# A change to a kernel

A Trainium2 kernel in Tile for eight cores. Each change is traced through the code before it is run; then its result is given, and at the end why.

## The inputs

From the reference program:

~~~python
D_MODEL = 1024
BATCH = 1
SEQ = 256
DEPTH = 4
GRID_W = 64
CTX_LEN = 256
N_MIXERS = 3
N_HEADS = 16
HEAD_DIM = D_MODEL // N_HEADS
WIN_H = 8
WIN_W = 16
CONV_W = 3
POOL_WINDOWS = (2, 4, 8, 16)
N_POOL_GROUPS = len(POOL_WINDOWS)
POOL_GC = D_MODEL // N_POOL_GROUPS
D_FF = ((8 * D_MODEL // 3 + 255) // 256) * 256
N_MOD = 6
EPS = 1e-6
N_LAYERS_A = (DEPTH + 2) // 3
N_LAYERS_B = (DEPTH + 1) // 3
N_LAYERS_C = DEPTH // 3
kernel_name = "hybrid_natten_shortconv_pool_dit"
_drawn_inputs = setup_float32
def setup_float32(seed: int = 0) -> dict:
    key = jax.random.key(0)
    ks = jax.random.split(key, 20)
    D, F = D_MODEL, D_FF
    f32 = jnp.float32
    def nrm(k, shape, s):
        return jax.random.normal(k, shape, f32) * s
    return {
        "x": nrm(ks[0], (BATCH, SEQ, D), 1.0),
        "c": nrm(ks[1], (BATCH, D), 1.0),
        "ctx": nrm(ks[2], (BATCH, CTX_LEN, D), 1.0),
        "c_ctx": nrm(ks[3], (D,), 1.0),
        "adaln_w": nrm(ks[4], (DEPTH, D, N_MOD * D), 0.5 * D ** -0.5),
        "adaln_b": nrm(ks[5], (DEPTH, N_MOD * D), 0.02),
        "norm_mix_g": 1.0 + nrm(ks[6], (DEPTH, D), 0.05),
        "norm_ffn_g": 1.0 + nrm(ks[7], (DEPTH, D), 0.05),
        "ffn_w1": nrm(ks[8], (DEPTH, D, F), D ** -0.5),
        "ffn_w3": nrm(ks[9], (DEPTH, D, F), D ** -0.5),
        "ffn_w2": nrm(ks[10], (DEPTH, F, D), F ** -0.5),
        "na_w_qkv": nrm(ks[11], (N_LAYERS_A, D, 3 * D), D ** -0.5),
        "na_w_o": nrm(ks[12], (N_LAYERS_A, D, D), D ** -0.5),
        "na_rpb": nrm(ks[13], (N_LAYERS_A, N_HEADS, 2 * WIN_H - 1, 2 * WIN_W - 1), 0.2),
        "sc_w_in": nrm(ks[14], (N_LAYERS_B, D, 3 * D), D ** -0.5),
        "sc_conv_w": nrm(ks[15], (N_LAYERS_B, CONV_W, D), CONV_W ** -0.5),
        "sc_w_out": nrm(ks[16], (N_LAYERS_B, D, D), D ** -0.5),
        "pool_w": nrm(ks[17], (N_LAYERS_C, N_POOL_GROUPS, POOL_GC, POOL_GC), POOL_GC ** -0.5),
        "pool_scale": 1.0 + nrm(ks[18], (N_LAYERS_C, D), 0.1),
        "final_g": 1.0 + nrm(ks[19], (D,), 0.05),
    }
def setup_float32(seed=0):
    import zlib
    import numpy as np
    out = dict(_drawn_inputs(seed))
    spreads = {}
    factors = {'na_rpb': 8.0}
    for name, (base, spread) in spreads.items():
        noise = np.random.default_rng([zlib.crc32(name.encode()), seed]).standard_normal(out[name].shape)
        drawn = base * np.exp(spread * noise) if base else spread * noise
        out[name] = __import__('jax').numpy.asarray(drawn.astype(out[name].dtype))
    for name, factor in factors.items():
        out[name] = (out[name] * factor).astype(out[name].dtype)
    return out
def setup_inputs():
    return {k: jnp.asarray(v).astype(jnp.bfloat16) for k, v in setup_float32(0).items()}
~~~

## The kernel

This version passes the check below.

~~~python
from concourse import mybir
import concourse.bass as bass
BF = mybir.dt.bfloat16
F32 = mybir.dt.float32
AL = mybir.AluOpType
AF = mybir.ActivationFunctionType
AX = mybir.AxisListType
GROUP = [list(range(8))]
S8 = ("core_a", "core_b", "hbm")
EPS = 1e-6
T = 256
WINDOW = 5
NB = {"x": 2, "c": 2, "x0": 1, "x1": 1}
def home(s, t):
    return (s, t) if len(s) == 1 else ("x", int(s[1]))
def si_of(s):
    return 0 if s[0] == "x" else 1
def shifts(t):
    return 2 if t == 0 else 0
def input_shard_spec():
    return {
        "x": (None, None, S8),
        "c": (None, S8),
        "ctx": (None, None, S8),
        "c_ctx": (S8,),
        "adaln_w": (None, S8, None),
        "norm_mix_g": (None, S8),
        "norm_ffn_g": (None, S8),
        "ffn_w1": (None, None, S8),
        "ffn_w3": (None, None, S8),
        "ffn_w2": (None, S8, None),
        "na_w_o": (None, None, S8),
        "na_rpb": (None, S8, None, None),
        "sc_conv_w": (None, None, S8),
        "sc_w_out": (None, None, S8),
        "pool_w": (None, ("core_a", "core_b"), None, "hbm"),
        "pool_scale": (None, S8),
        "final_g": (S8,),
    }
def chain(a, b):
    yield from a
    return (yield from b)
def both(*gens):
    out, live = [None] * len(gens), list(enumerate(gens))
    while live:
        for i, g in list(live):
            try:
                next(g)
            except StopIteration as e:
                out[i] = e.value
                live.remove((i, g))
                continue
            yield
    return out
class K:
    def __init__(self, tc, ins, outs, pools):
        self.tc, self.nc, self.ins, self.outs = tc, tc.nc, ins, outs
        self.cst, self.wt, self.ex, self.ac, self.ps = pools
        self.n = 0
        self.cc, self.sems, self.wq, self.open = {}, {}, [], None
    def psum(self, shape, tag, dtype=F32):
        self.n += 1
        return self.ps.tile(shape, dtype, name=f"{tag}_{self.n}", tag=tag, bufs={"mm": 4, "big": 2, "msc": 2}[tag])
    def act(self, shape, tag, dtype=F32, bufs=None):
        self.n += 1
        kw = {} if bufs is None else {"bufs": bufs}
        return self.ac.tile(shape, dtype, name=f"{tag}_{self.n}", tag=tag, **kw)
    def raw(self, t):
        return t[:].bitcast(mybir.dt.int32)
    def chan(self, stream, outs, ring=None):
        self.shut(True)
        outs = list(outs)
        block = self.tc.collective(replica_groups=GROUP, shared_outs=[t[:] for t in outs], sems=ring or len(outs), stream=stream)
        cc = block.__enter__()
        self.open = stream, block, cc, outs
        self.cc[stream] = cc
        self.sems[stream] = list(cc.sems)[-len(outs):]
    def shut(self, wait):
        if self.open:
            _, block, cc, outs = self.open
            if wait:
                cc.wait_entry_barrier(synchronizes=[t[:] for t in outs])
            block.__exit__(None, None, None)
            self.open = None
    def exch(self, out, src, pattern, kind, stream):
        self.send(self.cc[stream], out, src, pattern, kind, stream)
        if self.open and self.open[0] == stream:
            self.shut(False)
    def send(self, cc, out, src, pattern, kind, stream):
        r = self.sems[stream].pop(0)
        inc = cc.remote_dma_broadcast_einops(self.raw(out), self.raw(src), remote_sem=r, **{kind: pattern})
        cc.wait_inc(r, inc, acquire=[out[:]])
    def gbuf(self, kind, s, t):
        self.n += 1
        w = 128 if kind in ("Go", "Z") else 130 + shifts(t)
        hs, ht = home(s, t)
        tag = "G2" if kind == "Gf" else kind
        return self.ex.tile([128, 8, w], BF, name=f"{kind}{s}_{self.n}", tag=f"{tag}{ht}_{hs}", bufs=2 if tag in ("Gm", "G2") else 1)
    def wdma(self, out, in_):
        i = self.nc.sync.dma_start(out=out, in_=in_)
        if len(self.wq) >= WINDOW:
            self.tc.add_manual_dep(i.ins, self.wq[-WINDOW].ins.name,
                                   mybir.DependencyInfo(mybir.DependencyClass.Sync, mybir.DependencyReason.DATA), reason="window")
        self.wq.append(i)
    def setup(self):
        nc, ins, cst = self.nc, self.ins, self.cst
        self.pid = nc.sync.partition_id()
        pid = self.pid
        V = cst.tile([28, 128], BF, name="vecs")
        self.adw = {}
        cT = cst.tile([128, 2], BF, name="cT")
        self.xl = {s: cst.tile([128, 2, 128], BF, name=f"xl_{s}") for s in "cx"}
        q = nc.sync
        nc.scalar.dma_start(out=cT[:, 0:1], in_=ins["c"][0:1, :].rearrange("o p -> p o"))
        q.dma_start(out=cT[:, 1:2], in_=ins["c_ctx"][:].unsqueeze(1))
        self.load_adaln(0, 0, 2)
        q.dma_start(out=self.xl["c"][:], in_=ins["ctx"][0].rearrange("(t p) f -> p t f", p=128))
        q.dma_start(out=V[0:4, :], in_=ins["norm_mix_g"][:, :])
        q.dma_start(
            out=V[4:28, :],
            in_=ins["adaln_b"][:, :].rearrange("l (j c) -> (l j) c", j=6)[:, bass.ds(pid * 128, 128)],
        )
        self.W["qkv0"] = self.load_cols("wqkv0", ins["na_w_qkv"][0], 4, (1,))
        q.dma_start(out=self.xl["x"][:], in_=ins["x"][0].rearrange("(t p) f -> p t f", p=128))
        V2 = cst.tile([9, 128], BF, name="vecs2")
        q.dma_start(out=V2[0:4, :], in_=ins["norm_ffn_g"][:, :])
        q.dma_start(out=V2[4:5, :], in_=ins["final_g"][:].unsqueeze(0))
        q.dma_start(out=V2[5:8, :], in_=ins["sc_conv_w"][0])
        q.dma_start(out=V2[8:9, :], in_=ins["pool_scale"][0:1, :])
        self.V2 = V2
        self.W["qkv0"].update(self.load_cols("wqkv0", ins["na_w_qkv"][0], 4, (0, 2)))
        idf = cst.tile([128, 128], F32, name="idf")
        nc.gpsimd.memset(idf[:], 0.0)
        nc.gpsimd.affine_select(out=idf[:], in_=idf[:], compare_op=AL.not_equal, fill=1.0, base=0,
                                pattern=[[-1, 128]], channel_multiplier=1)
        hot = cst.tile([128, 1], F32, name="hot")
        nc.vector.memset(hot[:], 0.0)
        nc.scalar.activation(hot[:], hot[:], AF.Tanh)
        idb = cst.tile([128, 128], BF, name="idb")
        nc.vector.tensor_copy(idb[:], idf[:])
        self.hotw = cst.tile([128, 512], BF, name="hotw")
        nc.vector.memset(self.hotw[:], 0.25)
        self.mhalf = cst.tile([128, 2], F32, name="mhalf")
        nc.gpsimd.memset(self.mhalf[:], -0.5)
        ones = cst.tile([128, 1], BF, name="ones")
        nc.vector.memset(ones[:], 1.0)
        self.idf, self.idb, self.ones = idf, idb, ones
        th = cst.tile([128, 2], F32, name="cth")
        nc.scalar.activation(th[:], cT[:], AF.Tanh, scale=0.5)
        hc = cst.tile([128, 2], F32, name="chalf")
        nc.vector.tensor_scalar(hc[:], cT[:], 0.5, None, AL.mult)
        sc = cst.tile([128, 2], BF, name="silu_c")
        nc.vector.scalar_tensor_tensor(sc[:], th[:], 1.0, hc[:], AL.add, AL.mult)
        self.sc = sc
        self.pool_consts()
        self.pool_scalars()
        self.xT = {}
        self.V = V
    def residual_in(self, s):
        nc = self.nc
        pt = self.psum([128, 2, 128], "msc", BF)
        for t in range(2):
            nc.tensor.transpose(pt[:, t, :], self.xl[s][:, t, :], self.idb[:])
        yield
        for t in range(2):
            xt = self.act([128, 128], f"xT{t}_{s}", bufs=3)
            nc.vector.tensor_copy(xt[:], pt[:, t, :])
            self.xT[s, t] = xt[:]
            yield
    def vectors(self, V, n):
        nc, cst = self.nc, self.cst
        vps = self.psum([128, n], "msc", BF)
        nc.tensor.transpose(vps[:], V[:, :], self.idb[0:n, 0:n])
        yield
        VT = cst.tile([128, n], F32, name=f"VT{n}")
        nc.vector.tensor_copy(VT[:], vps[:])
        return VT
    def vec2(self):
        self.VT2 = yield from self.vectors(self.V2, 9)
        yield
        self.taps = self.cst.tile([128, 3, 128], BF, name="taps")
        for i in range(3):
            self.nc.vector.tensor_scalar(self.taps[:, i, :], self.idb[:], self.VT2[:, 5 + i:6 + i], None, AL.mult)
        yield
    def load_adaln(self, l, a, b):
        d = self.adw.setdefault(l, {})
        for j in range(a, b):
            d[j] = self.wt.tile([128, 1024], BF, name=f"adw{l}_{j}", tag="adw", bufs=8)
            n = 1024 if (l, j) < (0, 2) else 512
            for h in range(1024 // n):
                self.wdma(d[j][:, h * n:(h + 1) * n], self.ins["adaln_w"][l, :, j * 1024 + h * n:j * 1024 + (h + 1) * n])
    def adaln(self, l, j0, j1):
        nc, n, adw = self.nc, (j1 - j0) * 2, self.adw[l]
        ps = self.psum([128, 8, n], "msc")
        for c in range(8):
            for j in range(j0, j1):
                nc.tensor.matmul(ps[:, c, (j - j0) * 2:(j - j0) * 2 + 2], lhsT=adw[j][:, c * 128:(c + 1) * 128],
                                 rhs=self.sc[:], start=True, stop=True)
        yield
        snd = self.ex.tile([128, 8, n], F32, name=f"mods{l}_{j0}")
        nc.vector.tensor_copy(snd[:], ps[:])
        rcv = self.modr[(l, j0)]
        self.exch(rcv, snd, "R p S f -> S p R f", "rearrange", "m")
        yield
        if (l, j0) == (0, 0):
            self.VT = yield from self.vectors(self.V, 28)
            yield
    def adaln_recv(self, l, j0, j1):
        nc, rcv, M = self.nc, self.modr[(l, j0)], self.M[l]
        nc.vector.tensor_reduce(M[:, j0:j1, :].rearrange("p j s -> p (j s)"), rcv[:].rearrange("p r n -> p n r"), axis=AX.X, op=AL.add)
        yield
        for s in range(2):
            nc.vector.tensor_tensor(M[:, j0:j1, s], M[:, j0:j1, s], self.VT[:, 4 + l * 6 + j0:4 + l * 6 + j1], AL.add)
        yield
        A = self.A[l]
        for jj in (1, 4):
            if j0 <= jj < j1:
                g = self.VT if jj == 1 else self.VT2
                nc.vector.tensor_scalar(A[:, jj, :], M[:, jj, :], 1.0, g[:, l:l + 1], AL.add, AL.mult)
        if j0 <= 5 < j1:
            nc.vector.tensor_scalar(A[:, 5, :], M[:, 5, :], 0.5, None, AL.mult)
        if l == 2 and j0 <= 2 < j1:
            nc.vector.tensor_scalar(A[:, 2, :], M[:, 2, :], self.VT2[:, 8:9], None, AL.mult)
        yield
    def adalns(self):
        yield from self.adaln(0, 0, 2)
        yield from self.adaln_recv(0, 0, 2)
        yield "first"
        yield from self.vec2()
        yield from self.adaln(0, 2, 6)
        yield from self.adaln_recv(0, 2, 6)
        yield "r0"
        for l in (1, 2, 3):
            yield from self.adaln(l, 0, 6)
            yield from self.adaln_recv(l, 0, 6)
            yield f"r{l}"
    def load_cols(self, name, src, parts, js=(0, 1, 2)):
        t = {j: self.wt.tile([128, 8, 128], BF, name=f"{name}{j}", tag=f"w3x{j}", bufs=2) for j in js}
        for j in js:
            for h in range(parts):
                n = 8 // parts
                self.wdma(t[j][:, n * h:n * h + n, :], src[128 * n * h:128 * n * (h + 1), bass.ds(self.pid * 128 + j * 1024, 128)].rearrange("(k p) c -> p k c", p=128))
        return t
    def load_o(self, name, src):
        t = self.wt.tile([128, 8, 128], BF, name=name, tag="wo", bufs=2)
        for h in range(4):
            self.wdma(t[:, 2 * h:2 * h + 2, :], src[256 * h:256 * h + 256].rearrange("(k p) c -> p k c", p=128))
        return t
    def load_ffn(self, l):
        nc = self.nc
        w1 = self.wt.tile([128, 8, 352], BF, name=f"w1_{l}", tag="w1", bufs=2)
        w3 = self.wt.tile([128, 8, 352], BF, name=f"w3_{l}", tag="w3", bufs=2)
        w2 = self.wt.tile([128, 3, 1024], BF, name=f"w2_{l}", tag="w2", bufs=2)
        for h in range(4):
            for w, nm in ((w1, "ffn_w1"), (w3, "ffn_w3")):
                self.wdma(w[:, 2 * h:2 * h + 2, :], self.ins[nm][l, 256 * h:256 * h + 256].rearrange("(k p) c -> p k c", p=128))
        for k in range(3):
            m = 128 if k < 2 else 96
            for h in range(2):
                self.wdma(w2[0:m, k, 512 * h:512 * h + 512], self.ins["ffn_w2"][l, 128 * k:128 * k + m, 512 * h:512 * h + 512])
        return w1, w3, w2
    def bias_consts(self):
        nc = self.nc
        self.raw_b = raw = self.act([128, 4, 219], "rpb_raw", BF, bufs=1)
        h = self.ins["na_rpb"]
        for half, dr0 in ((0, 5), (1, 4)):
            src = bass.AP(tensor=h[:, :, :, :].tensor, offset=dr0 * 31 - 48, ap=[[1, 64], [465, 4], [1, 219]])
            self.wdma(raw[half * 64:(half + 1) * 64], src)
        self.mask = mask = self.cst.tile([128, 64], BF, name="wmask")
        nc.gpsimd.memset(mask[:], 0.0)
        for half in range(2):
            m = mask[half * 64:(half + 1) * 64]
            nc.gpsimd.affine_select(out=m[:, 0:48], in_=m[:, 0:48], compare_op=AL.is_ge, fill=-1e30,
                                    base=-55, pattern=[[1, 48]], channel_multiplier=1)
            nc.gpsimd.affine_select(out=m[:, 16:64], in_=m[:, 16:64], compare_op=AL.is_ge, fill=-1e30,
                                    base=54, pattern=[[-1, 48]], channel_multiplier=-1)
        flip = self.cst.tile([128, 128], BF, name="flip")
        nc.gpsimd.memset(flip[:], 0.0)
        for half in range(2):
            fs = flip[:, half * 64:(half + 1) * 64]
            nc.gpsimd.affine_select(out=fs, in_=fs, compare_op=AL.not_equal, fill=1.0, base=-63 - 64 * half,
                                    pattern=[[1, 64]], channel_multiplier=1)
        self.flip = flip
        self.B = self.cst.tile([128, 4, 6, 64], BF, name="rpbT")
    def biases(self):
        for lh in range(4):
            r = self.raw_b[:, lh, :]
            win = bass.AP(tensor=r.tensor, offset=r.offset, ap=[list(r.ap[0]), [31, 6], [1, 64]])
            self.nc.vector.tensor_tensor(self.B[:, lh], win, self.mask[:].unsqueeze(1).to_broadcast([128, 6, 64]), AL.add)
            yield
            if lh == 1:
                yield from self.pool_matrix()
    def pool_consts(self):
        nc, cst = self.nc, self.cst
        self.df = cst.tile([128, 2, T], F32, name="pm_d")
        nc.gpsimd.iota(self.df[:], pattern=[[-128, 2], [1, T]], base=0, channel_multiplier=-1, allow_small_or_imprecise_dtypes=True)
        self.ed = cst.tile([128, 2, 8], F32, name="pm_e")
        for i, (b, st) in enumerate(((0, 1), (8, -1))):
            nc.gpsimd.iota(self.ed[:, i, :], pattern=[[st, 8]], base=b, channel_multiplier=0, allow_small_or_imprecise_dtypes=True)
    def pool_scalars(self):
        nc, cst = self.nc, self.cst
        vp = nc.vector.partition_id()
        self.grp = vp // 2
        tab = cst.tile([128, 4, 4], F32, name="pm_tab")
        for w in range(4):
            h = float(1 << w)
            for i, v in enumerate((h, 1 - h, 2 * h, 0.5 / h)):
                nc.gpsimd.memset(tab[:, w, i:i + 1], v)
        self.tab = tab
    def pool_matrix(self):
        nc, cst = self.nc, self.cst
        self.pm_h = h = cst.tile([128, 4], F32, name="pm_h")
        nc.vector.tensor_copy(h[:].unsqueeze(1), self.tab[:, bass.ds(self.grp, 1), :])
        self.PM = cst.tile([128, 2, T], BF, name="PM")
        cnt = cst.tile([128, 2, 8], F32, name="pm_c")
        self.pm_i = inv = cst.tile([128, T], F32, name="pm_i")
        nc.vector.tensor_scalar(cnt[:], self.ed[:], h[:, 0:1], h[:, 2:3], AL.add, AL.min)
        nc.vector.tensor_copy(inv[:, 8:T - 8], h[:, 3:4].to_broadcast([128, T - 16]))
        nc.vector.reciprocal(inv[:, 0:8], cnt[:, 0, :])
        nc.vector.reciprocal(inv[:, T - 8:T], cnt[:, 1, :])
        yield
        for t in range(2):
            yield from self.pool_rows(t)
    def pool_rows(self, t):
        nc, h, inv = self.nc, self.pm_h, self.pm_i
        a = self.act([128, T], "pm_a", bufs=1)
        b = self.act([128, T], "pm_b", bufs=1)
        nc.vector.scalar_tensor_tensor(a[:], self.df[:, t, :], h[:, 0:1], inv[:], AL.is_le, AL.mult)
        yield
        nc.vector.scalar_tensor_tensor(b[:], self.df[:, t, :], h[:, 1:2], a[:], AL.is_ge, AL.mult)
        yield
        d, e = t * 128, (1 - t) * 128
        nc.vector.tensor_tensor(self.PM[:, t, d:d + 128], b[:, d:d + 128], self.idf[:], AL.subtract)
        nc.vector.tensor_copy(self.PM[:, t, e:e + 128], b[:, e:e + 128])
        yield
    def norm_prep(self, l, half, s, t):
        hs, ht = home(s, t)
        P = self.ex.tile([128, 130 + shifts(t)], BF, name=f"P{l}{half}{s}{t}", tag=f"P{ht}_{hs}", bufs=2)
        if shifts(t):
            self.nc.vector.tensor_copy(P[:, 128:130], self.M[l][:, 3 * half, :])
        yield
        return P
    def norm_a(self, s, t, P, scale):
        nc, xT = self.nc, self.xT[s, t]
        sq = self.act([128, 128], "xsq", BF, bufs=4)
        nc.scalar.activation(sq[:], xT, AF.Square)
        yield
        if scale is not None:
            nc.vector.tensor_scalar(P[:, 0:128], xT, scale, None, AL.mult)
            yield
        return sq
    def norm_send(self, kind, s, t, P, sq, into=None):
        nc = self.nc
        pss = self.psum([128, 1], "msc")
        nc.tensor.matmul(pss[:], lhsT=sq[:], rhs=self.ones[:], start=True, stop=True)
        yield
        c = 128 + shifts(t)
        nc.vector.tensor_scalar(P[:, c:c + 2].bitcast(F32), pss[:], 1 / 1024, EPS / 8, AL.mult, AL.add)
        G = self.dst[s, kind].pop(0)
        self.exch(G, P, "R p f -> S p R f", "repeat", s)
        if into is not None:
            into[t] = G
        yield
        return G
    def rs_col(self, G, dtype=F32):
        nc = self.nc
        nt = len(G)
        m = self.act([128, nt], "rs_m", bufs=4)
        for t, g in enumerate(G):
            c = 128 + shifts(t)
            nc.vector.tensor_reduce(m[:, t:t + 1], g[:, :, c:c + 2].bitcast(F32).rearrange("p r t -> p t r"), axis=AX.X, op=AL.add)
            yield
        rs = self.act([128, nt], "rs" if dtype == F32 else "rsb", dtype, bufs=6)
        nc.gpsimd.tensor_tensor(rs[:], m[:], self.mhalf[:, 0:nt], AL.pow)
        yield
        return rs
    def rs_row(self, rs):
        nc, nt = self.nc, rs.shape[1]
        rp = self.psum([128, nt, 128], "msc")
        for t in range(nt):
            nc.tensor.matmul(rp[:, t, :], lhsT=rs[:, t:t + 1].to_broadcast([128, 128]), rhs=self.idb[:], start=True, stop=True)
        yield
        R = self.act([128, nt, 128], "R", bufs=4)
        nc.scalar.copy(R[:], rp[:])
        yield
        return R
    def proj(self, G, w_of, M=128):
        nc = self.nc
        ps = self.psum([128, len(G), 130], "mm")
        for t, g in enumerate(G):
            n = 128 + shifts(t)
            for k in range(8):
                nc.tensor.matmul(ps[0:M, t, 0:n], lhsT=w_of(k), rhs=g[:, k, 0:n], start=(k == 0), stop=(k == 7))
            yield
        return ps
    def tok(self, ps, M=128):
        return ps[0:M, :, 0:128]
    def shift(self, ps, s, M=128, scale=None):
        c = 128 + si_of(s)
        b = self.act([128, 1], "b", bufs=12)
        if scale is None:
            self.nc.scalar.copy(b[0:M, :], ps[0:M, 0, c:c + 1])
        else:
            self.nc.scalar.activation(b[0:M, :], ps[0:M, 0, c:c + 1], AF.Copy, scale=scale)
        return b
    def qk(self, ps, R, s, nm, d):
        nc = self.nc
        f = 0.125 if nm == "q" else 1.0
        t = self.act([128, 2, 128], "qk_t", bufs=3)
        nc.vector.tensor_tensor(t[:], self.tok(ps), R[:], AL.mult)
        yield
        b = self.shift(ps, s, scale=f)
        o = self.act([128, T], f"{nm}_{s}", BF, bufs=1)
        nc.scalar.activation(o[:], t[:].rearrange("p a b -> p (a b)"), AF.Identity, bias=b[:], scale=f)
        d[nm] = o
        yield
    def qkv(self, l, s, G, d):
        nc, c, w = self.nc, 128 + si_of(s), self.W[f"qkv{l}"]
        ps = {"k": (yield from self.proj(G, lambda k: w[1][:, k, :]))}
        if "q" in d:
            yield from self.phase(4 if l else 1, s)
        rs = yield from self.rs_col(G)
        if "q" in d:
            ps["q"] = yield from self.proj(G, lambda k: w[0][:, k, :])
        rb = self.act([128, 2], "rsb", BF, bufs=6)
        nc.vector.tensor_copy(rb[:], rs[:])
        yield
        R = yield from self.rs_row(rb)
        for nm in ps:
            yield from self.qk(ps[nm], R, s, nm, d)
        pv = self.psum([128, 3, 128], "mm")
        for t in (2, 0, 1):
            for k in range(8):
                lhs = G[t][:, k, 0:128] if t < 2 else G[0][:, k, c:c + 1].to_broadcast([128, 128])
                nc.tensor.matmul(pv[:, t, :], lhsT=lhs, rhs=w[2][:, k, :], start=(k == 0), stop=(k == 7))
            yield
        vb = self.act([128, 128], "vb", bufs=2)
        nc.scalar.copy(vb[:], pv[:, 2, :])
        yield
        d["v"] = v = self.act([128, 2, 128], f"v_{s}", BF, bufs=1)
        for t in range(2):
            nc.vector.scalar_tensor_tensor(v[:, t, :], pv[:, t, :], rs[:, t:t + 1], vb[:], AL.mult, AL.add)
            yield
    def scores(self, q, kvs, lbias, out):
        nc = self.nc
        nb = len(kvs)
        tiles = {}
        for t in range(2):
            for h in range(2):
                hs = slice(h * 64, (h + 1) * 64)
                key = (h, t) if nb == 2 else h
                if key not in tiles:
                    tiles[key] = self.psum([128, 2, T], "mm")
                S = tiles[key]
                for j, kv in reversed(list(enumerate(kvs))):
                    nc.tensor.matmul(S[:, j if nb == 2 else t, :], lhsT=q[hs, t * 128:(t + 1) * 128], rhs=kv["k"][hs, :],
                                     start=True, stop=lbias is None or j == 1)
                if lbias is not None:
                    d0 = 2 - 2 * t
                    nc.tensor.matmul(S[:, 0, :], lhsT=self.flip[:], rhs=self.B[:, lbias * 2 + h, d0:d0 + 4, :].rearrange("p a b -> p (a b)"), start=False, stop=True)
                out[h, t] = S[:] if nb == 2 else S[:, t, :]
                yield
    def softmax(self, S, W):
        nc = self.nc
        S = S()
        if W == 512:
            S = S.rearrange("p a b -> p (a b)")
        nm = self.act([128, 1], "nmax", bufs=4)
        nc.vector.tensor_reduce(nm[:], S, axis=AX.X, op=AL.max, negate=True)
        yield
        P = self.act([128, W], "P", BF, bufs=4)
        sm = self.act([128, 1], "psumr", bufs=4)
        nc.scalar.activation(P[:], S, AF.Exp, bias=nm[:], accum_out=sm[:])
        yield
        r = self.act([128, 1], "rcp", bufs=4)
        nc.vector.reciprocal(r[:], sm[:])
        yield
        Pn = self.act([128, W], "Pn", BF, bufs=4)
        nc.vector.tensor_scalar(Pn[:], P[:], r[:], None, AL.mult)
        yield
        return Pn
    def attend(self, s, l, kvs, t):
        nc = self.nc
        nk = 2 * len(kvs)
        S = self.S[s, l]
        Pn = yield from both(*(self.softmax(lambda h=h: S[h, t], nk * 128) for h in range(2)))
        PT = []
        for h in range(2):
            tp = self.psum([128, nk, 128], "big", BF)
            for k in range(nk):
                nc.tensor.transpose(tp[:, k, :], Pn[h][:, k * 128:(k + 1) * 128], self.idb[:])
            yield
            PT.append(self.act([128, nk, 128], f"PT{h}", BF, bufs=2))
            (nc.scalar.copy if h == 0 or nk == 4 and t == 0 else nc.vector.tensor_copy)(PT[h][:], tp[:])
            yield
        po = self.psum([128, 128], "msc")
        for h in range(2):
            hs = slice(h * 64, (h + 1) * 64)
            for k in range(nk):
                nc.tensor.matmul(po[hs, :], lhsT=kvs[k // 2]["v"][:, k % 2, hs], rhs=PT[h][:, k, :], start=(k == 0), stop=(k == nk - 1))
        yield
        o = self.ex.tile([128, 128], BF, name=f"o{l}_{s}{t}", tag=f"o{t}_{s}", bufs=2)
        nc.vector.tensor_copy(o[:], po[:])
        self.o_send(o, s, t)
        yield
    def o_send(self, o, s, t):
        G = self.dst[s, f"Go{t}"].pop(0)
        self.Go[s, t] = G
        self.exch(G, o, "R p f -> S p R f", "repeat", s)
    def out_proj(self, w, gate, s, t):
        ps = self.psum([128, 128], "msc")
        for k in range(8):
            self.nc.tensor.matmul(ps[:], lhsT=w[:, k, :], rhs=self.Go[s, t][:, k, :], start=(k == 0), stop=(k == 7))
        yield
        self.residual(ps[:], gate, s, t)
        yield
    def residual(self, ps, gate, s, t):
        hs, ht = home(s, t)
        xn = self.act([128, 128], f"xT{ht}_{hs}", bufs=3)
        self.nc.vector.scalar_tensor_tensor(xn[:], ps, gate, self.xT[s, t], AL.mult, AL.add)
        self.xT[s, t] = xn[:]
    def ffn(self, l, s, G):
        nc, nb = self.nc, NB[s]
        w1, w3, w2 = self.W[f"f{l}"]
        rows = (128, 128, 96)
        own = s if nb == 2 else "xc"[int(s[1])]
        a = [self.act([128, nb, 128], f"a{i}_{own}", BF, bufs=1) for i in range(3)]
        wide = [128, nb, 128]
        def gate_a(i, p1, p3):
            m = rows[i]
            t1 = self.act(wide, f"t1_{own}", bufs=2)
            nc.vector.tensor_tensor(t1[0:m], self.tok(p1, m), R[0:m], AL.mult)
            yield
            t3 = self.act(wide, f"t3_{own}", bufs=2)
            nc.vector.tensor_tensor(t3[0:m], self.tok(p3, m), R[0:m], AL.mult)
            yield
            b1, hb = self.shift(p1, s, m), self.shift(p1, s, m, 0.5)
            h1 = self.act(wide, f"h1_{own}", BF, bufs=2)
            nc.scalar.activation(h1[0:m], t1[0:m], AF.Identity, bias=b1[0:m])
            yield
            th = self.act(wide, f"th_{own}", bufs=2)
            nc.scalar.activation(th[0:m], t1[0:m], AF.Tanh, bias=hb[0:m], scale=0.5)
            yield
            b3 = self.shift(p3, s, m)
            h3 = self.act(wide, f"h3_{own}", BF, bufs=2)
            nc.scalar.activation(h3[0:m], t3[0:m], AF.Identity, bias=b3[0:m])
            yield
            return h1, h3, th
        def gate_b(i, h1, h3, th):
            m = rows[i]
            g = self.act(wide, f"g_{own}", BF, bufs=2)
            nc.vector.tensor_tensor(g[0:m], h1[0:m], h3[0:m], AL.mult)
            yield
            nc.vector.scalar_tensor_tensor(a[i][0:m], th[0:m], 1.0, g[0:m], AL.add, AL.mult)
            yield
        def half(i, j):
            m, w = rows[i], (w1, w3)[j]
            return self.proj(G, lambda k: w[:, k, i * 128:i * 128 + m], m)
        p = yield from half(0, 0)
        if l == 2:
            yield from self.phase(3, s)
        rs = yield from self.rs_col(G, BF)
        q = yield from half(0, 1)
        R = yield from self.rs_row(rs)
        R = R[:]
        ga = yield from gate_a(0, p, q)
        p = yield from half(1, 0)
        q = yield from half(1, 1)
        gb = yield from gate_a(1, p, q)
        yield from gate_b(0, *ga)
        p = yield from half(2, 0)
        q = yield from half(2, 1)
        yield from gate_b(1, *gb)
        ga = yield from gate_a(2, p, q)
        self.down[s] = [[self.psum([128, 4, 128], tag) for tag in ("big", "mm")] for _ in range(nb)], a, w2
        for t in range(nb):
            for b in range(2):
                self.down_part(s, t, b, (0, 1))
                yield
        yield from gate_b(2, *ga)
    def down_part(self, s, t, b, kts):
        banks, a, w2 = self.down[s]
        for o in range(4):
            mt = b * 4 + o
            for kt in kts:
                m = (128, 128, 96)[kt]
                self.nc.tensor.matmul(banks[t][b][:, o, :], lhsT=w2[0:m, kt, mt * 128:(mt + 1) * 128], rhs=a[kt][0:m, t, :],
                                      start=(kt == 0 and o == 0), stop=(kt == 2 and o == 3))
    def ffn_send(self, l, s, t):
        nc = self.nc
        hs, ht = home(s, t)
        Y = self.ex.tile([128, 8, 128], BF, name=f"Y{l}{s}{t}", tag=f"Y{ht}_{hs}", bufs=1)
        for b in range(2):
            self.down_part(s, t, b, (2,))
            yield
            (nc.scalar.copy, nc.vector.tensor_copy)[b](Y[:, 4 * b:4 * b + 4, :], self.down[s][0][t][b][:])
            if b == 0:
                yield
        Z = self.dst[s, f"Z{t}"].pop(0)
        self.exch(Z, Y, "R p S f -> S p R f", "rearrange", s)
        self.Z[s, t] = Z
        yield
    def ffn_sum(self, l, s, t):
        nc, si = self.nc, si_of(s)
        ps = self.psum([128, 128], "msc")
        for k in range(8):
            nc.tensor.matmul(ps[:], lhsT=self.idb[:], rhs=self.Z[s, t][:, k, :], start=(k == 0), stop=(k == 7))
        yield
        self.residual(ps[:], self.A[l][:, 5, si:si + 1], s, t)
        yield
    def conv(self, G, s, win):
        nc = self.nc
        pc = yield from self.proj(G, lambda k: win[1][:, k, :])
        yield from self.phase(2, s)
        rs = yield from self.rs_col(G, BF)
        pv = yield from self.proj(G, lambda k: win[2][:, k, :])
        R = yield from self.rs_row(rs)
        wide = [128, 2, 128]
        tcv = self.act(wide, f"t1_{s}", bufs=2)
        nc.vector.tensor_tensor(tcv[:], self.tok(pc), R[:], AL.mult)
        yield
        tv = self.act(wide, f"t3_{s}", bufs=2)
        nc.vector.tensor_tensor(tv[:], self.tok(pv), R[:], AL.mult)
        yield
        bc, bv = self.shift(pc, s), self.shift(pv, s)
        gc = self.act(wide, f"h1_{s}", BF, bufs=2)
        nc.scalar.activation(gc[:], tcv[:], AF.Identity, bias=bc[:])
        yield
        cv = self.act([128, T + 2], "cv", BF, bufs=2)
        nc.vector.memset(cv[:, 0:1], 0.0)
        nc.vector.memset(cv[:, T + 1:T + 2], 0.0)
        flat = "p a b -> p (a b)"
        nc.vector.scalar_tensor_tensor(cv[:, 1:T + 1], tv[:].rearrange(flat), bv[:], gc[:].rearrange(flat), AL.add, AL.mult)
        yield
        pb = yield from self.proj(G, lambda k: win[0][:, k, :])
        tb = self.act(wide, f"th_{s}", bufs=2)
        nc.vector.tensor_tensor(tb[:], self.tok(pb), R[:], AL.mult)
        yield
        bb = self.shift(pb, s)
        yield
        pt = self.psum([128, T], "msc")
        self.cv[s] = tb, bb, pt
        for i in range(3):
            nc.tensor.matmul(pt[:], lhsT=self.taps[:, i, :], rhs=cv[:, i:i + T], start=(i == 0), stop=(i == 2))
        yield
    def conv_out(self, s, t):
        tb, bb, pt = self.cv[s]
        o = self.ex.tile([128, 128], BF, name=f"oc_{s}{t}", tag=f"o{t}_{s}", bufs=2)
        self.nc.vector.scalar_tensor_tensor(o[:], tb[:, t, :], bb[:], pt[:, t * 128:(t + 1) * 128], AL.add, AL.mult)
        self.o_send(o, s, t)
        yield
    def poolmix(self, G, s):
        nc, si = self.nc, si_of(s)
        us = []
        for t in range(2):
            us.append(self.act([128, 2, 128], f"usel{t}", BF, bufs=2))
            nc.vector.tensor_copy(us[t][:], G[t][:, bass.ds(self.grp * 2, 2), 0:128])
            yield
        rs = yield from self.rs_col(G)
        pz = self.psum([128, 2, 128], "msc")
        for t in range(2):
            for k in range(2):
                nc.tensor.matmul(pz[:, t, :], lhsT=us[t][:, k, :], rhs=self.W["pw"][:, k, :], start=(k == 0), stop=(k == 1))
            yield
        z = []
        for t in range(2):
            z.append(self.act([128, 128], f"z{t}", BF, bufs=2))
            nc.scalar.activation(z[t][:], pz[:, t, :], AF.Copy, scale=rs[:, t:t + 1])
            yield
        self.pooled[s] = ps = self.psum([128, T], "msc")
        for t in range(2):
            nc.tensor.matmul(ps[:], lhsT=z[t][:], rhs=self.PM[:, t, :], start=(t == 0), stop=(t == 1))
        yield
    def final(self, s, t):
        nc = self.nc
        hs, ht = home(s, t)
        P = self.ex.tile([128, 132], BF, name=f"Pf{s}", tag=f"P{ht}_{hs}", bufs=2)
        nc.vector.memset(P[:, 128:130], 0.0)
        yield
        yield from self.ffn_sum(3, s, t)
        sq = yield from self.norm_a(s, t, P, None)
        u = self.act([128, 128], "uf", BF, bufs=2)
        nc.vector.tensor_scalar(u[:], self.xT[s, t], self.VT2[:, 4:5], None, AL.mult)
        yield
        pt = self.psum([128, 128], "big", BF)
        nc.tensor.transpose(pt[:], u[:], self.idb[:])
        yield
        nc.vector.tensor_copy(P[:, 0:128], pt[:])
        yield
        G = yield from self.norm_send("Gf0", s, t, P, sq)
        rs = yield from self.rs_col([G])
        O = self.ex.tile([128, 8, 128], BF, name=f"O{t}{s}", tag=f"Y{ht}_c", bufs=1)
        nc.vector.tensor_scalar(O[:, 0:6], G[:, 0:6, 0:128], rs[:], None, AL.mult)
        yield
        nc.scalar.activation(O[:, 6:8], G[:, 6:8, 0:128], AF.Copy, scale=rs[:])
        nc.sync.dma_start(out=self.outs[0][0, ht * 128:(ht + 1) * 128, :], in_=O[:].rearrange("p r f -> p (r f)"))
        yield
    def phase(self, i, s):
        kinds = (("Gm",), ("Go", "G2", "Z", "Gm"), ("Go", "G2", "Z", "Gm", "G2"), ("Z", "Gm"), ("Go",), ("G2", "Z", "Gf"))[i]
        outs = []
        for k in kinds:
            for t in range(NB[s]):
                G = self.gbuf(k, s, t)
                self.dst.setdefault((s, f"{k}{t}"), []).append(G)
                outs.append(G)
        self.chan(s, outs)
        yield
    def norm(self, kind, l, s, t, P, scale, before):
        yield from before
        sq = yield from self.norm_a(s, t, P, scale)
        yield from self.norm_send(f"{kind}{t}", s, t, P, sq, self.G[s, kind, l])
    def stream(self, s):
        yield from self.phase(0, s)
        yield from self.residual_in(s)
        for l in range(4):
            yield f"L{l}"
            G = self.G[s, "Gm", l]
            if l in (0, 3):
                d = self.kv[l, s]
                if l == 0 or s == "x":
                    d["q"] = None
                yield from self.qkv(l, s, G, d)
                if l == 0 or s == "x":
                    yield from self.scores(d["q"], self.kvs(l, s), l // 3 if s == "x" else None, self.S[s, l])
                if l:
                    return
            elif l == 1:
                yield from self.conv(G, s, self.W["win"])
            else:
                yield from self.poolmix(G, s)
            yield f"O{l}"
            yield from self.ffn(l, s, self.G[s, "G2", l])
    def kvs(self, l, s):
        return [self.kv[l, "x"], self.kv[l, "c"]] if s == "x" else [self.kv[l, "c"]]
    def pool_out(self, s, t):
        self.residual(self.pooled[s][:, t * 128:(t + 1) * 128], self.A[2][:, 2, si_of(s):si_of(s) + 1], s, t)
        yield
    def block(self, s, t):
        si = si_of(s)
        for l in range(4):
            M, A = self.M[l], self.A[l]
            P = yield from self.norm_prep(l, 0, s, t)
            yield from self.norm("Gm", l, s, t, P, A[:, 1, si:si + 1], self.ffn_sum(l - 1, s, t) if l else ())
            yield f"g{l}"
            if l == 3 and s == "c":
                return
            if l in (0, 3):
                yield from self.attend(s, l, self.kvs(l, s), t)
            elif l == 1:
                yield from self.conv_out(s, t)
            if l == 3:
                break
            P = yield from self.norm_prep(l, 1, s, t)
            before = self.pool_out(s, t) if l == 2 else self.out_proj(self.W[f"o{l}"], M[:, 2, si:si + 1], s, t)
            yield from self.norm("G2", l, s, t, P, A[:, 4, si:si + 1], before)
            yield f"o{l}"
            yield from self.ffn_send(l, s, t)
        yield from self.tail(f"x{t}", t)
    def tail(self, s, t):
        M, A = self.M[3], self.A[3]
        yield from self.phase(5, s)
        P = yield from self.norm_prep(3, 1, s, 0)
        self.xT[s, 0] = self.xT["x", t]
        self.Go[s, 0] = self.Go["x", t]
        yield from self.norm("G2", 3, s, 0, P, A[:, 4, 0:1], self.out_proj(self.W["o3"], M[:, 2, 0:1], s, 0))
        yield from self.ffn(3, s, self.G[s, "G2", 3])
        yield from self.ffn_send(3, s, 0)
        yield from self.final(s, 0)
    def loads(self):
        self.load1()
        yield
        self.load1f()
        yield
        self.load2()
        yield
        self.load3()
        yield
    def warm(self, n):
        ps = self.psum([128, 512], "msc")
        for _ in range(n):
            self.nc.tensor.matmul(ps[:], lhsT=self.idb[:], rhs=self.hotw[:], start=True, stop=True)
    def ordered(self, text):
        for tok in text.split():
            name, n = tok[:-len(tok.lstrip("abcdelwxyz"))], int(tok.lstrip("abcdelwxyz"))
            if name == "w":
                self.warm(n)
                continue
            for _ in range(n):
                next(self.gen[name])
    def load1(self):
        self.load_adaln(1, 0, 6)
        self.W["win"] = self.load_cols("win", self.ins["sc_w_in"][0], 4, (1, 2, 0))
        self.W["o1"] = self.load_o("wout", self.ins["sc_w_out"][0])
    def load1f(self):
        self.W["f1"] = self.load_ffn(1)
    def load2(self):
        self.load_adaln(2, 0, 6)
        self.W["pw"] = self.cst.tile([128, 2, 128], BF, name="pw")
        self.wdma(self.W["pw"][:], self.ins["pool_w"][0, 0].rearrange("(k p) c -> p k c", p=128))
        self.W["f2"] = self.load_ffn(2)
    def load3(self):
        self.load_adaln(3, 0, 6)
        self.W["qkv3"] = self.load_cols("wqkv1", self.ins["na_w_qkv"][1], 4, (1, 2, 0))
        self.W["o3"] = self.load_o("wo1", self.ins["na_w_o"][1])
        self.W["f3"] = self.load_ffn(3)
    def run(self):
        nc, cst, ins = self.nc, self.cst, self.ins
        self.dst, self.W, self.Go, self.Z, self.cv, self.pooled, self.down = {}, {}, {}, {}, {}, {}, {}
        self.G = {(s, k, l): [None] * NB[s] for s in NB for k in ("Gm", "G2") for l in range(4)}
        self.kv = {(l, s): {} for l in (0, 3) for s in "cx"}
        self.S = {(s, l): {} for s in "cx" for l in (0, 3)}
        self.M = [cst.tile([128, 6, 2], F32, name=f"M{l}") for l in range(4)]
        self.A = [cst.tile([128, 6, 2], F32, name=f"A{l}") for l in range(4)]
        self.modr = {k: self.ex.tile([128, 8, n * 2], F32, name=f"modr{k[0]}_{k[1]}")
                     for k, n in (((0, 0), 2), ((0, 2), 4), ((1, 0), 6), ((2, 0), 6), ((3, 0), 6))}
        self.chan("m", self.modr.values(), ring=72)
        self.setup()
        self.load_adaln(0, 2, 6)
        self.bias_consts()
        self.W["o0"] = self.load_o("wo0", ins["na_w_o"][0])
        self.W["f0"] = self.load_ffn(0)
        self.gen = {"c": self.stream("c"), "x": self.stream("x"), "d": self.block("c", 0), "e": self.block("c", 1), "y": self.block("x", 0), "z": self.block("x", 1),
                    "a": self.adalns(), "b": self.biases(), "l": self.loads()}
        self.ordered("""
            e1 l4 z1 c1 x1 a1 c1 w1 a3 c1 a2 d2 y1 c2 x1 a2 e1 d4 e4 w2 x1 y2 x2 z2 a1 c6 y1 c1 y2 c5 x1 c2 z3 a2 c4 w1 c8 d1 x2 e1 d1 e4 a1 d1 e3 d1
            x2 e1 d1 b1 a1 e2 d1 e1 x2 d1 b1 d2 b1 d2 e1 d1 b1 d1 a1 b1 x3 e2 d1 b1 a1 b1 x1 a2 b1 d1 x1 e1 b1 x2 d1 b1 x2 e1 x1 d1 x1 e1 b1 d2 e1 d1
            e1 x1 d2 e2 x4 y1 x1 y2 x2 z1 y1 c1 y1 z2 c1 y2 z1 c4 y2 z3 y2 c2 z1 y1 z1 c1 y1 z1 c1 z1 c2 y2 z1 c7 z1 c3 y1 c1 z2 c1 y1 c3 y3 c1 y2 c4
            z1 a1 z3 c2 z1 c1 z2 a1 c2 x1 c4 a1 c2 x4 d3 e3 x1 d1 x2 e2 x12 a1 e1 x1 d3 x1 e1 x6 d1 e1 x6 a2 x1 d4 x4 e4 x4 y3 z3 c1 y1 c1 z2 y1 c7 y4
            z1 c2 y3 c2 z1 c3 z3 c1 x1 c3 d2 e2 z2 d2 e1 d2 e1 d1 x3 d2 e2 x3 e1 x2 e2 a1 x7 c1 x1 a1 c1 x1 c3 x2 c1 y2 z2 c2 a4 c11 y1 c1 z1 c1 y1 c1
            z1 c6 y2 z1 y1 c4 y2 c2 z4 c7 x1 c2 x4 d3 x3 d2 e1 x1 e2 x3 e2 x7 d1 x3 d1 x4 e1 x1 d1 e1 x1 e1 x4 d1 e1 d1 e1 d2 e3 x3 d1 x8 c1 y1 c1 z1
            c3 y2 c2 z2 y1 c2 y1 z2 c2 d1 e1 d2 e1 d1 y1 d2 e4 y1 z1 y2 w1 z1 y1 c1 z2 y2 z1 c1 z3 y1 c11 x5 c7 x1 w1 c1 x1 c9 x1 c1 x1 c1 x2 c1 a1 c2
            y1 c1 z1 y2 z2 c2 y1 c1 y2 z1 c1 z2 c4 d3 e1 x1 e1 d1 e1 x1 a1 e2 x7 a1 x11 e1 x2 e1 x1 a1 x2 d3 x4 d1 e1 x6 a2 x1 d4 x4 e4 x4 y3 z3 c1 y1
            c1 y1 z2 c5 y2 z1 y2 z1 y3 z2 w1 z3 c2 x1 c2 x9 c1 x13 y1 x1 y2 c1 z1 y1 x1 y1 c1 y4 c2 y2 z2 y1 z2 w1 y1 z4 y2 z5 y2 z2 y3 w1 y2 z2 w1 z2
            w1 z1 y3 z1 y3 w1 y4 z3 y5 z2 y2 z1 y2 z3 y2 z5 y2 z1 y1 z1 y2 z6 y1 z2 y1 z1 y3 z2 y2 z3 y1 z1 y1 z1 y1 z1 y1 z3 y1 w1 z1 w1 z1 w3 y2 z1
            y3 z1 y2 z1 y1 z5 y2 z2 y2 z2
        """)
        for g in self.gen.values():
            assert next(g, 0) == 0
def kernel(tc, ins, outs):
    with tc.sbuf_pool(name="cst", bufs=1) as cst, tc.sbuf_pool(name="wt", bufs=1) as wt, \
            tc.sbuf_pool(name="ex", bufs=1) as ex, tc.sbuf_pool(name="ac", bufs=2) as ac, \
            tc.psum_pool(name="ps", bufs=1) as ps:
        E = mybir.EngineType
        with tc.manual_schedule(engines={E.PE, E.Activation, E.DVE, E.Pool}):
            K(tc, ins, outs, (cst, wt, ex, ac, ps)).run()
~~~

## The check

Each version is built for the chip and then run in the instruction-level simulator with its race detector on. The run must end, and the outputs must be finite and agree with the reference within bounds. A version can fail by a data race, a semaphore race, a deadlock, NaN or inf, wrong values, a read of memory that it has not written, or a refusal by the build. The simulator fills memory that was never written with NaN and refuses most reads of bytes that still belong to an earlier tile. Tile gives a tile its slot at its first write; tiles of one tag take their slots in the order in which the code first writes them, while other ready work may be reordered; a deadlock over slots is found when the kernel is built.

## Change 1, to the kernel above

~~~diff
--- before.py
+++ after.py
@@ -380,8 +380,10 @@
         for t in range(nt):
             nc.tensor.matmul(rp[:, t, :], lhsT=rs[:, t:t + 1].to_broadcast([128, 128]), rhs=self.idb[:], start=True, stop=True)
         yield
-        R = self.act([128, nt, 128], "R", bufs=4)
-        nc.scalar.copy(R[:], rp[:])
+        return rp
+    def row_copy(self, rp):
+        R = self.act([128, rp.shape[1], 128], "R", bufs=4)
+        self.nc.scalar.copy(R[:], rp[:])
         yield
         return R
     def proj(self, G, w_of, M=128):
@@ -526,7 +528,8 @@
         own = s if nb == 2 else "xc"[int(s[1])]
         a = [self.act([128, nb, 128], f"a{i}_{own}", BF, bufs=1) for i in range(3)]
         wide = [128, nb, 128]
-        def gate_a(i, p1, p3):
+        def gate_a(i, p1, p3, copy=False):
+            nonlocal R
             m = rows[i]
             t1 = self.act(wide, f"t1_{own}", bufs=2)
             nc.vector.tensor_tensor(t1[0:m], self.tok(p1, m), R[0:m], AL.mult)
@@ -534,6 +537,8 @@
             t3 = self.act(wide, f"t3_{own}", bufs=2)
             nc.vector.tensor_tensor(t3[0:m], self.tok(p3, m), R[0:m], AL.mult)
             yield
+            if copy:
+                R = (yield from self.row_copy(rp))[:]
             b1, hb = self.shift(p1, s, m), self.shift(p1, s, m, 0.5)
             h1 = self.act(wide, f"h1_{own}", BF, bufs=2)
             nc.scalar.activation(h1[0:m], t1[0:m], AF.Identity, bias=b1[0:m])
@@ -561,9 +566,9 @@
             yield from self.phase(3, s)
         rs = yield from self.rs_col(G, BF)
         q = yield from half(0, 1)
-        R = yield from self.rs_row(rs)
-        R = R[:]
-        ga = yield from gate_a(0, p, q)
+        rp = yield from self.rs_row(rs)
+        R = rp[:]
+        ga = yield from gate_a(0, p, q, copy=True)
         p = yield from half(1, 0)
         q = yield from half(1, 1)
         gb = yield from gate_a(1, p, q)
@@ -622,6 +627,7 @@
         tv = self.act(wide, f"t3_{s}", bufs=2)
         nc.vector.tensor_tensor(tv[:], self.tok(pv), R[:], AL.mult)
         yield
+        R = yield from self.row_copy(R)
         bc, bv = self.shift(pc, s), self.shift(pv, s)
         gc = self.act(wide, f"h1_{s}", BF, bufs=2)
         nc.scalar.activation(gc[:], tcv[:], AF.Identity, bias=bc[:])
@@ -822,17 +828,17 @@
         self.gen = {"c": self.stream("c"), "x": self.stream("x"), "d": self.block("c", 0), "e": self.block("c", 1), "y": self.block("x", 0), "z": self.block("x", 1),
                     "a": self.adalns(), "b": self.biases(), "l": self.loads()}
         self.ordered("""
-            e1 l4 z1 c1 x1 a1 c1 w1 a3 c1 a2 d2 y1 c2 x1 a2 e1 d4 e4 w2 x1 y2 x2 z2 a1 c6 y1 c1 y2 c5 x1 c2 z3 a2 c4 w1 c8 d1 x2 e1 d1 e4 a1 d1 e3 d1
-            x2 e1 d1 b1 a1 e2 d1 e1 x2 d1 b1 d2 b1 d2 e1 d1 b1 d1 a1 b1 x3 e2 d1 b1 a1 b1 x1 a2 b1 d1 x1 e1 b1 x2 d1 b1 x2 e1 x1 d1 x1 e1 b1 d2 e1 d1
-            e1 x1 d2 e2 x4 y1 x1 y2 x2 z1 y1 c1 y1 z2 c1 y2 z1 c4 y2 z3 y2 c2 z1 y1 z1 c1 y1 z1 c1 z1 c2 y2 z1 c7 z1 c3 y1 c1 z2 c1 y1 c3 y3 c1 y2 c4
-            z1 a1 z3 c2 z1 c1 z2 a1 c2 x1 c4 a1 c2 x4 d3 e3 x1 d1 x2 e2 x12 a1 e1 x1 d3 x1 e1 x6 d1 e1 x6 a2 x1 d4 x4 e4 x4 y3 z3 c1 y1 c1 z2 y1 c7 y4
-            z1 c2 y3 c2 z1 c3 z3 c1 x1 c3 d2 e2 z2 d2 e1 d2 e1 d1 x3 d2 e2 x3 e1 x2 e2 a1 x7 c1 x1 a1 c1 x1 c3 x2 c1 y2 z2 c2 a4 c11 y1 c1 z1 c1 y1 c1
-            z1 c6 y2 z1 y1 c4 y2 c2 z4 c7 x1 c2 x4 d3 x3 d2 e1 x1 e2 x3 e2 x7 d1 x3 d1 x4 e1 x1 d1 e1 x1 e1 x4 d1 e1 d1 e1 d2 e3 x3 d1 x8 c1 y1 c1 z1
-            c3 y2 c2 z2 y1 c2 y1 z2 c2 d1 e1 d2 e1 d1 y1 d2 e4 y1 z1 y2 w1 z1 y1 c1 z2 y2 z1 c1 z3 y1 c11 x5 c7 x1 w1 c1 x1 c9 x1 c1 x1 c1 x2 c1 a1 c2
-            y1 c1 z1 y2 z2 c2 y1 c1 y2 z1 c1 z2 c4 d3 e1 x1 e1 d1 e1 x1 a1 e2 x7 a1 x11 e1 x2 e1 x1 a1 x2 d3 x4 d1 e1 x6 a2 x1 d4 x4 e4 x4 y3 z3 c1 y1
-            c1 y1 z2 c5 y2 z1 y2 z1 y3 z2 w1 z3 c2 x1 c2 x9 c1 x13 y1 x1 y2 c1 z1 y1 x1 y1 c1 y4 c2 y2 z2 y1 z2 w1 y1 z4 y2 z5 y2 z2 y3 w1 y2 z2 w1 z2
-            w1 z1 y3 z1 y3 w1 y4 z3 y5 z2 y2 z1 y2 z3 y2 z5 y2 z1 y1 z1 y2 z6 y1 z2 y1 z1 y3 z2 y2 z3 y1 z1 y1 z1 y1 z1 y1 z3 y1 w1 z1 w1 z1 w3 y2 z1
-            y3 z1 y2 z1 y1 z5 y2 z2 y2 z2
+            e1 l4 z1 c1 x1 a1 c1 a4 c1 a1 d2 y1 c2 x1 a2 e1 d4 e4 w2 x1 y2 x2 z2 y1 z1 c5 y2 c1 a1 c1 a1 c6 z2 c4 x1 c6 w1 c2 d1 x2 e1 d1 e2 x2 e1 w2
+            a1 x1 w1 d1 e1 a1 e2 d2 e1 b1 e1 b1 x1 e2 a1 d1 e1 x1 d1 x1 d1 b1 x2 d1 e1 d2 e2 b1 d1 b1 d1 a1 d1 b2 a1 e1 b1 d1 e2 a2 x2 d1 b1 x3 b1 x1
+            d1 b1 d1 e2 x1 e2 d4 x4 y1 x1 y2 x2 z1 y2 z1 c1 z1 y1 c1 y1 z1 c1 y2 c1 z1 c2 y1 z2 y1 z1 c1 y1 c4 z1 y1 z2 c1 y1 z1 c5 y1 c4 z1 c1 y1 c1
+            z2 c4 y2 c6 y1 c1 y1 z1 y2 c1 z1 c3 z2 c1 z1 c4 z2 d3 e1 a1 e1 d1 e1 a1 x1 e2 x6 a1 x4 a1 d2 x1 a2 x8 e1 x1 d1 x6 e1 x1 d1 e1 x5 d2 x1 d2
+            e2 x1 e2 x6 c1 x2 y3 z3 c1 y2 c3 z2 c7 y1 c1 y3 c3 y1 z1 y2 c1 z1 c3 z1 d2 z2 e2 x1 z2 w1 d1 w1 d1 e1 d3 x3 d2 e1 x1 e2 x2 e1 x1 e2 x4 a1
+            x4 c1 x1 c2 a1 x1 c2 x2 c1 y1 z2 c1 y1 a1 c4 y1 c2 y1 c7 z1 c7 z1 c1 y2 z1 y1 c5 z1 y2 z1 c1 z2 a1 c1 a2 c5 x1 c3 x4 d3 e1 x1 e1 d1 e1 x1
+            d1 e2 x13 e1 d1 x1 e1 x1 d1 x6 e2 d3 x5 e1 d2 x1 e3 d1 x6 c1 x3 c3 y1 c1 z1 y2 c2 z2 y1 c2 y1 z2 c2 d1 e1 d2 e1 w1 e1 d1 w1 d2 e3 y1 z1 y2
+            z1 c1 y1 z2 y1 c1 y3 c10 z4 c1 x1 c9 x5 c1 x1 c7 x1 c1 x1 c3 x2 a1 c1 y1 z1 y1 z2 c1 a1 y1 z1 c2 y1 c1 y2 z2 c5 d3 e3 x1 d1 x1 a1 x3 a1 x2
+            d1 a2 x1 e2 x13 e1 x1 d1 x1 e1 x4 d1 x1 e2 x1 d1 e1 x6 e2 d2 x1 d2 x8 y3 z3 c1 y1 c1 y1 z2 c3 y2 z1 c1 y2 z1 y3 z2 c2 z3 w2 x11 c1 x8 w1
+            x2 w1 x1 y1 x1 y2 x1 z1 y1 c1 z2 c1 y3 c1 z2 y2 c1 z2 y2 c2 y1 z3 y1 z1 y1 w1 z1 y2 z2 y1 w1 z1 y3 w1 z1 y1 z1 y1 z4 y2 z1 y7 z2 y1 z1 y5
+            z1 y1 z3 y1 z1 y1 z1 y3 z1 w1 z5 y5 z7 y1 z4 y4 z1 y2 z3 y3 z3 y1 z4 y1 z1 y1 w2 y3 z1 y1 z1 y2 z1 y1 z5 y2 z1 y1 z1 y1 z1 w2 z1
         """)
         for g in self.gen.values():
             assert next(g, 0) == 0
~~~

### Trace

1. The diff, in order.
   - `rs_row` now ends at `return rp`: the result is the PSUM tile of tag "msc" (2 slots), F32, shape [128, nt, 128]. One yield goes.
   - The new `row_copy` makes the SBUF tile "R" (bufs=4) with `nc.scalar.copy`, then yields.
   - `gate_a` gains `copy`, `nonlocal R`, and a copy placed after t1 and t3.
   - `ffn` binds `rp` and `R = rp[:]`, and calls `gate_a(0, p, q, copy=True)`.
   - `conv` calls `row_copy(R)` after `tcv` and `tv`.
   - The text for `ordered` is replaced.
   - `qkv` and `qk` are not edited, but `qkv` calls `rs_row`.

2. Names. Does `nonlocal R` bind? `ffn` assigns `R = rp[:]` in its own body, so the enclosing name exists, and the generator body runs only after that assignment. `rp` is likewise assigned before `gate_a(0, ...)` runs. For the main stream `R[0:m]` slices an access pattern of shape [128, 2, 128]; for the tail it is [128, 1, 128]. After the copy, `(yield from self.row_copy(rp))[:]` gives the SBUF pattern of the same shape. Calls i=1 and i=2 come after call 0 has finished in the same generator, so they read SBUF. In `conv`, `R` is the tile, `rp.shape[1]` is 2, and `R[:]` for `tb` is then SBUF. The names close.

3. Who writes the bytes of `rp`? The loop `for t in range(nt)` runs one matmul for each t, `start=True, stop=True`, over all 128 columns. For nt=2 this is 2 * 128 * 4 = 1024 bytes, inside one 2 KiB bank. The second matmul's start clears the bits of the bank but not the data of the first, as the Trainium skill's page on PSUM states, and nothing accumulates afterwards. Every byte read has been written.

4. Are the operands of the first user in `ffn` legal? The line is `nc.vector.tensor_tensor(t1[0:m], self.tok(p1, m), R[0:m], AL.mult)`. `p1` comes from `proj`, which returns `self.psum([128, len(G), 130], "mm")`, and `tok` only slices it. So in0 is in PSUM. In the passing code R was the SBUF tile filled by `nc.scalar.copy`; now R is `rp[:]`, so in1 is in PSUM too. Both are tensor streams; neither is a [P, 1] pointer scalar. The Trainium skill (PSUM page) says that a VectorE instruction may take at most one tensor input from PSUM, and that with two, trn2 reads the second as zeros and reports no error. The second operand here is R, the reciprocal RMS row. Thus t1 = p1 * 0 = 0, and t3 likewise, for i=0 of each `ffn`.

5. Following the same operand through `qk`: `nc.vector.tensor_tensor(t[:], self.tok(ps), R[:], AL.mult)`. `R = yield from self.rs_row(rb)` in `qkv` is now the PSUM tile, with no `row_copy` on that path at all. `ps["k"]` and `ps["q"]` are "mm" PSUM tiles. By the same rule t is 0, and `o = Identity(t * scale + b)` is only the bias column: each token gets the same k and the same q. All scores of a head before `B` become one constant, so attention in layers 0 and 3 depends on the position bias alone. For the first call, in layer 0 of stream c, softmax becomes uniform over 256 keys.

6. `conv`: `tcv` and `tv` multiply `self.tok(pc)` and `self.tok(pv)` by `R[:]` before `R = yield from self.row_copy(R)`. Both pairs lie in PSUM, so both products are zero, and gc and cv hold only shift terms. `tb` comes after the copy and has one PSUM input, so it keeps its value.

7. Could the zeros make NaN? In `softmax` the row maximum is finite, exp of 0 is 1 and the sum is at least 1. In `gate_a`, tanh of the half bias is finite. `norm_send` still adds `EPS / 8` per core before the power. No division by zero arises, so the values stay finite.

8. Does the build refuse the pair instead? The printed lines hold no check on this, and the page's statement that no error is reported concerns the chip. The builder's own checks are left out here, so a refusal remains possible without being shown.

9. PSUM bank order. `rp` is read by DVE and then by Activation in `row_copy`. Tile records both accesses and serialises a same-bank pair of two engines within a tensor, so no collision follows. `p1` and `rp` are separate tiles in separate banks, and VectorE alone reads them in one instruction. No data race is found there.

10. Slots. "msc" has two slots, and `rp` now lives until the last `qk` or until `row_copy`, which extends its life by several steps. Is there a cycle? In `ffn`, the steps between the matmul of `rp` and its copy are two DVE operations on "mm" tiles already complete, and nothing in them allocates "msc". The other generators can take "msc" between these steps. A third tile's PE write may have to wait for the last reader of `rp`; a cycle arises if work that depends on that write, or on PE work behind it, stands ahead of the `rp` reader on its queue. Checking every interleaving in the new text is not completed here, so this stays a possibility and no finding.

11. Step counts. `biases` yields 4 + 1 + 6 = 11 times. In the new text the b entries are 1, 1, 1, 1, 1, 2, 1, 1, 1 and, at the following line, 1: that is 10 before the last entry and 11 with it. This agrees. `qkv` loses one step per call, while `ffn` and `conv` keep theirs by the moved yield. The remaining totals were not summed.

12. Weighing. The certain fault is the pair of PSUM tensor inputs in `qk`, `gate_a(0)` and `conv`, which is met on every schedule, first in layer 0's `qk`. With the second operand read as zeros, k and q lose their token content and the gates lose a third of their normalised input; the output should then be finite and far from the reference. A refusal of that operand by the build ranks second, and a slot deadlock from the longer life of `rp` third. Should the simulator read both operands normally, the version would pass. The forecast is wrong values.

Verdict before the run: it gives wrong values (chance of passing: 27 in 100).

### Result

The version was refused by the build.

~~~text
AssertionError: tensor_tensor: in0 and in1 cannot both be in PSUM; an instruction reads at most one non-scalar input from PSUM (copy one to SBUF first)
~~~

## Why change 1 failed

Another version passed the same check. Against the failing version (the hunks that bear on the fault; one other is left out):

~~~diff
--- before.py
+++ after.py
@@ -380,10 +380,8 @@
         for t in range(nt):
             nc.tensor.matmul(rp[:, t, :], lhsT=rs[:, t:t + 1].to_broadcast([128, 128]), rhs=self.idb[:], start=True, stop=True)
         yield
-        return rp
-    def row_copy(self, rp):
-        R = self.act([128, rp.shape[1], 128], "R", bufs=4)
-        self.nc.scalar.copy(R[:], rp[:])
+        R = self.act([128, nt, 128], "R", bufs=4)
+        nc.scalar.copy(R[:], rp[:])
         yield
         return R
     def proj(self, G, w_of, M=128):
@@ -528,8 +526,7 @@
         own = s if nb == 2 else "xc"[int(s[1])]
         a = [self.act([128, nb, 128], f"a{i}_{own}", BF, bufs=1) for i in range(3)]
         wide = [128, nb, 128]
-        def gate_a(i, p1, p3, copy=False):
-            nonlocal R
+        def gate_a(i, p1, p3):
             m = rows[i]
             t1 = self.act(wide, f"t1_{own}", bufs=2)
             nc.vector.tensor_tensor(t1[0:m], self.tok(p1, m), R[0:m], AL.mult)
@@ -537,8 +534,6 @@
             t3 = self.act(wide, f"t3_{own}", bufs=2)
             nc.vector.tensor_tensor(t3[0:m], self.tok(p3, m), R[0:m], AL.mult)
             yield
-            if copy:
-                R = (yield from self.row_copy(rp))[:]
             b1, hb = self.shift(p1, s, m), self.shift(p1, s, m, 0.5)
             h1 = self.act(wide, f"h1_{own}", BF, bufs=2)
             nc.scalar.activation(h1[0:m], t1[0:m], AF.Identity, bias=b1[0:m])
@@ -566,9 +561,9 @@
             yield from self.phase(3, s)
         rs = yield from self.rs_col(G, BF)
         q = yield from half(0, 1)
-        rp = yield from self.rs_row(rs)
-        R = rp[:]
-        ga = yield from gate_a(0, p, q, copy=True)
+        R = yield from self.rs_row(rs)
+        R = R[:]
+        ga = yield from gate_a(0, p, q)
         p = yield from half(1, 0)
         q = yield from half(1, 1)
         gb = yield from gate_a(1, p, q)
@@ -627,7 +622,6 @@
         tv = self.act(wide, f"t3_{s}", bufs=2)
         nc.vector.tensor_tensor(tv[:], self.tok(pv), R[:], AL.mult)
         yield
-        R = yield from self.row_copy(R)
         bc, bv = self.shift(pc, s), self.shift(pv, s)
         gc = self.act(wide, f"h1_{s}", BF, bufs=2)
         nc.scalar.activation(gc[:], tcv[:], AF.Identity, bias=bc[:])
~~~

The deciding rule, stated by the message and in the PSUM skill page, is that a VectorE instruction reads at most one non-scalar input from PSUM.

The change ends `rs_row` with `return rp`, the "msc" PSUM tile. `qkv` is not edited: `R = yield from self.rs_row(rb)` passes that tile to `qk`, where `nc.vector.tensor_tensor(t[:], self.tok(ps), R[:], AL.mult)` takes in0 from `proj`'s "mm" PSUM tile and in1 from `rp`. Both are tensor streams, so the builder asserts while it traces the instruction. The message names no line. The first site met is likely this one, in layer 0, since `qkv` precedes `conv` and `ffn` in every stream. `gate_a(0, ...)`, with its t1 and t3, and `conv`, with `tcv` and `tv`, hold the same pair, because their copies come after those reads.

In the passing kernel the same `tensor_tensor` lines were protected by `nc.scalar.copy(R[:], rp[:])` inside `rs_row`, which made R an SBUF tile. The repair restores that copy before every user and drops `row_copy` and `R = rp[:]`. This cures the fault; it does not merely silence the assertion.

On a chip. The build refuses this version, so no program exists and nothing reaches a chip.

The trace in hindsight. Steps 4 to 6 found the right operands. Step 8 was true as far as it went: the printed lines hold no check, the page's statement concerns the chip, and a refusal stayed possible. Step 12 went wrong when it ranked that refusal second and forecast wrong values. It was assumed without a test that the builder would emit an operand pair that the page forbids, although the check as described lists refusal by the build. Legality should have been settled at step 4, before any values were followed.

Step 5 also errs: for stream x, `kvs` holds the x and the c keys, and `shift(ps, s)` takes a different column for each. Constant k would give two constants per head, not one, so attention would not rest on the position bias alone. Step 12's "a third" is 128 of 352 rows, about 36%. Its claim that the version "would pass" if both operands were read normally was not shown either, since steps 10 and 11 left the slots and the step totals open.

Step 10 left a possible slot cycle open. It is not run, and the passing version copies inside `rs_row`, so that longer life of `rp` is gone.

To carry over. When a change hands a PSUM tile to code that used an SBUF copy, list every VectorE tensor operation that reads it, unedited callers included. A second non-scalar PSUM input there is refused when the kernel is built.
